# A change to a kernel

A Trainium2 kernel in Tile. Each change is traced through the code before it is run; then its result is given, and at the end why.

## The inputs

From the reference program:

~~~python
D_MODEL = 1024
BATCH = 1
SEQ = 256
DEPTH = 2
HEAD_DIM = 64
SWA_HEADS = 8
SWA_KV_HEADS = 2
SWA_WINDOW = 128
SWA_BLOCK = SWA_WINDOW
RWKV_HEADS = 8
RWKV_DIM = RWKV_HEADS * HEAD_DIM
RWKV_W_LORA = 64
RWKV_A_LORA = 64
RWKV_G_LORA = 128
RWKV_GN_EPS = 64e-5
NSA_HEADS = 16
NSA_KV_HEADS = 4
CMP_LEN = 32
CMP_STRIDE = 16
CMP_HIDDEN = 256
SEL_LEN = 64
N_SEL = 8
NSA_WINDOW = 256
NSA_QBLOCK = 64
N_BRANCH = 3
D_FF = 2816
CONV_WIDTH = 3
NORM_EPS = 1e-6
N_EVEN = (DEPTH + 1) // 2
N_ODD = DEPTH // 2
SWA_Q_COLS = SWA_HEADS * HEAD_DIM
SWA_KV_COLS = SWA_KV_HEADS * HEAD_DIM
SWA_COLS = SWA_Q_COLS + 2 * SWA_KV_COLS
RWKV_SPLITS = (RWKV_DIM, RWKV_DIM, RWKV_DIM, RWKV_W_LORA, RWKV_A_LORA, RWKV_G_LORA)
RWKV_COLS = sum(RWKV_SPLITS)
HY_COLS = SWA_COLS + RWKV_COLS
HY_OUT = SWA_Q_COLS + RWKV_DIM
NSA_KV_COLS = NSA_KV_HEADS * HEAD_DIM
NSA_SPLITS = (NSA_HEADS * HEAD_DIM,) + (NSA_KV_COLS,) * 6 + (NSA_HEADS * N_BRANCH,)
NSA_COLS = sum(NSA_SPLITS)
N_MIXERS = 2
def setup_inputs(seed=0):
    out = dict(first_inputs(seed))
    for name, value in second_inputs(seed + 1).items():
        if name != "x":
            out[name + "_2"] = value
    return out
def setup_inputs(seed=0):
    import zlib
    import numpy as np
    out = dict(_drawn_inputs(seed))
    spreads = {}
    factors = {'swa_sinks': 2.867,
     'rwkv_ln_b': 5.994,
     'nsa_cmp_pos_k': 8.0,
     'ffn_conv_b': 6.701,
     'b_mod_2': 2.996,
     'ssd_conv_b_2': 8.0,
     'ssd_d_2': 8.0,
     'ssd_norm_g_2': 4.263,
     'mla_q_norm_g_2': 8.0,
     'mla_kv_norm_g_2': 8.0,
     'mla_w_uq_2': 2.71,
     'mla_q_head_g_2': 8.0,
     'mla_k_head_g_2': 8.0}
    for name, (base, spread) in spreads.items():
        noise = np.random.default_rng([zlib.crc32(name.encode()), seed]).standard_normal(out[name].shape)
        drawn = base * np.exp(spread * noise) if base else spread * noise
        out[name] = jnp.asarray(drawn.astype(out[name].dtype))
    for name, factor in factors.items():
        out[name] = (out[name] * factor).astype(out[name].dtype)
    return out
~~~

## The kernel

This version passes the check below. Parts that the changes do not touch are left out, as marked.

~~~python
import math
from contextlib import ExitStack
import numpy as np
import concourse.bass as bass
import concourse.tile as tile
from concourse import mybir
F32 = mybir.dt.float32
F32R = mybir.dt.float32r
I32 = mybir.dt.int32
AF = mybir.ActivationFunctionType
ALU = mybir.AluOpType
AX = mybir.AxisListType
PSUM = bass.MemoryType.PSUM
D_MODEL = 1024
T = 256
NC8 = 8
D_FF = 2816
EPS = 1e-6
# ... lines 19 to 24 stand in the diff
    def __init__(self):
        self.parts, self.off, self.n = [], {}, 0
    def add(self, name, a):
        a = np.asarray(a, np.float32).reshape(128, -1)
        self.off[name] = (self.n, a.shape[1])
        self.parts.append(a)
        self.n += a.shape[1]
def make_consts():
# ... lines 33 to 35 left out
    cb.add("ident", np.eye(128))
    same = (p // 64) == (j // 64)
    strict = ((p < j) & same).astype(np.float32)
    incl = ((p <= j) & same).astype(np.float32)
    cb.add("mk", np.concatenate([strict, strict, incl, incl], 1))
# ... lines 41 to 54 left out
    cb.add("negd", np.where(dist >= 0, -dist, NEG))
    b = np.zeros((128, 2, 4, 2, 2, 15), np.float32)
    for qb in range(2):
        t = qb * 128 + np.arange(128)
        for r in range(4):
            for pp in range(2):
                for half in range(2):
# ... lines 62 to 74 left out
class Net:
    def __init__(self, ctx, tc, ins):
        self.tc = tc
        self.nc = tc.nc
        self.ins = ins
        self.cp = ctx.enter_context(tc.tile_pool(name="const", bufs=1))
        self.wp = ctx.enter_context(tc.tile_pool(name="weights", bufs=1))
        self.ap = ctx.enter_context(tc.tile_pool(name="acts", bufs=1))
        self.pp = ctx.enter_context(tc.tile_pool(name="psum", bufs=1, space=PSUM))
# ... lines 84 to 88 left out
    def uid(self, s):
        self.n += 1
        return f"{s}_{self.n}"
    def mm_ps(self):
        return self.pp.tile([128, 512], F32, name=self.uid("mm"), tag="mm", bufs=4)
    def acc_ps(self):
        return self.pp.tile([128, 512], F32, name=self.uid("ac"), tag="acc", bufs=4)
    def t(self, shape, name, dt=F32):
        n = int(np.prod(shape[1:]))
        tag, bufs = next((f"t{m}", b) for m, b in ((16, 24), (64, 12), (128, 8), (256, 12), (257, 2)) if n <= m)
        if n > 128 and n <= 256:
            tag = "k1"
        return self.ap.tile(list(shape), dt, name=self.uid(name), tag=tag, bufs=bufs)
    def k1(self, shape=(128, 256), dt=F32):
        return self.ap.tile(list(shape), dt, name=self.uid("k1"), tag="k1", bufs=12)
    def k2(self, shape=(128, 512)):
        return self.ap.tile(list(shape), F32, name=self.uid("k2"), tag="k2", bufs=5)
    def k4(self, shape=(128, 1024), dt=F32):
        return self.ap.tile(list(shape), dt, name=self.uid("k4"), tag="k4", bufs=K4)
    def u4(self, n):
        return self.ap.tile([128, 4, n], F32R, name=self.uid("u4"), tag="k4", bufs=K4)
    def rw(self, shape=(128, 1024)):
        return self.ap.tile(list(shape), F32, name=self.uid("rw"), tag="rw", bufs=RW)
# ... lines 112 to 119 left out
        self.ident = self.const("ident")
# ... lines 121 to 124 left out
    def more_consts(self):
# ... lines 126 to 128 left out
        for h in range(2):
            s = self.cp.tile([128, 128], F32, name=f"hsel{h}")
            nc.vector.memset(s, 0.0)
            hs = slice(h * 64, h * 64 + 64)
            nc.vector.tensor_copy(s[hs, h * 64:h * 64 + 64], self.const("istk")[hs])
            self.hsel.append(s)
        self.sinks = self.cp.tile([128, 8], F32, name="sinks")
        if "swa_sinks" in self.ins:
            nc.sync.dma_start(self.sinks, self.ins["swa_sinks"].to_broadcast([128, 8]))
    def load_cols(self, items):
# ... lines 139 to 141 left out
        rows = []
# ... lines 143 to 160 left out
        raw = self.wp.tile([128, nk * nc_], F32, name=self.uid("raw"), tag="raw", bufs=NRAW)
        rv = raw.rearrange("p (k c) -> p k c", k=nk)
        for view, ap in parts:
            self.nc.sync.dma_start(view(rv), ap)
        return rv
    def sub(self, v, perm=None, ahead=False):
        nc = self.nc
        a, b = v.shape[1], v.shape[2]
        tile_ = (lambda g: self.ap.tile([128, a * b], F32R, name=self.uid(g), tag="rw", bufs=RW)) if ahead else \
            (lambda g: self.wp.tile([128, a * b], F32R, name=self.uid(g), tag=g, bufs=NHL))
        out = [tile_(g).rearrange("p (a b) -> p a b", a=a) for g in ("hi", "lo")]
        if perm is None:
            nc.scalar.copy(out[0], v)
            nc.vector.tensor_sub(out[1], v, out[0].bitcast(F32))
        else:
            for k in range(a):
                h, l = perm[1](out[0][:, k]), perm[1](out[1][:, k])
                nc.scalar.copy(h, perm[0](v[:, k]))
                nc.vector.tensor_sub(l, perm[0](v[:, k]), h.bitcast(F32))
        return out
    def fm(self, w, ah, al, n=256, p=None):
        p = p if p is not None else self.mm_ps()
        for k in range(8):
            self.mm3(p[:, :n], w[0][:, k], w[1][:, k], ah[k][:, :n], al[k][:, :n], k == 0, k == 7)
        return p
    def fm_first(self, ws, ah, al, n=256):
        ps = [self.mm_ps() for _ in ws]
# ... lines 188 to 199 left out
    def hl(self, n):
# ... lines 201 to 206 left out
        for _ in range(2):
            ts_ = [self.k4([128, per, 256], F32R) for _ in range(m)]
            out.append([ts_[j // per][:, j % per] for j in range(n)])
        return out
    def rstd(self, srcs, D=1024, eps=EPS, ps=None):
        nc = self.nc
        acc = None
        for s in srcs:
            acc = self.add_square(acc, s)
        return self.rstd_of(acc, D, eps, ps)[0]
    def add_square(self, acc, s):
        sq = self.k1()
# ... lines 219 to 223 left out
    def rstd_of(self, acc, D=1024, eps=EPS, ps=None):
        nc = self.nc
        ps = (ps or self.acc_ps)()
        for tt in range(2):
# ... lines 228 to 234 left out
    def spread(self, r, ps=None):
        nc = self.nc
        bc = (ps or self.acc_ps)()
        for tt in range(2):
# ... lines 239 to 245 left out
    def prepare(self):
        self.prep = self.pres.pop(0)() if self.pres else None
# ... lines 248 to 253 left out
            p["uh"] = [tiles[0][c // 4][:, c % 4] for c in range(8)]
            p["ul"] = [tiles[1][c // 4][:, c % 4] for c in range(8)]
# ... lines 256 to 273 left out
        ps = self.fm_first(p["ws"], *a)
# ... lines 275 to 303 left out
        return dict(g=g, shift=shift, ws=[self.sub(raws[i][:, :, cs[j]], ahead=True) for j in range(2) for i in range(2)])
    def ffn(self, x, Wa, Wb, Wd, elem):
# ... lines 306 to 312 left out
        uh, ul, ps0, rb, _ = self.start(x, [raw[:, :, cs[0]] for raw in raws])
# ... lines 314 to 343 left out
        acc = [self.acc_ps() for _ in range(4)]
# ... lines 345 to 353 left out
    def to_out(self, acc, ws, ah, al, first, last):
        n = len(ws)
        order = [(j, m) for m in range(8) for j in range(n)] if last else [(j, m) for j in range(n) for m in range(8)]
        for j, m in order:
            c = slice(m * 128, (m + 1) * 128)
            self.mm3(acc[m // 2][:, (m % 2) * 256:(m % 2) * 256 + 256], ws[j][0][:, 0, c], ws[j][1][:, 0, c], ah[j], al[j],
                     first and j == 0 and m % 2 == 0, last and j == n - 1, skip_group_check=True)
    def pre_conv_ffn(self, layer):
        W = self.ins["ffn_w_up"][layer]
        return self.pre_ffn(self.cols["ffn_pre"][:, layer * 8:layer * 8 + 8], None, W[:, :D_FF], W[:, D_FF:])
    def conv_ffn(self, x, layer):
        nc, ins = self.nc, self.ins
        cw = [self.cols[f"convw{layer}{i}"] for i in range(3)]
        cb = self.cols[f"convb{layer}"]
        W = ins["ffn_w_up"][layer]
# ... lines 369 to 386 left out
        for ins in self.behind:
# ... lines 388 to 401 left out
        for tt in range(2):
# ... lines 403 to 410 left out
    def store_x(self, x, dst):
        nc = self.nc
        for tt in range(2):
# ... lines 414 to 419 left out
            nc.sync.dma_start(dst[tt * 128:(tt + 1) * 128, :], st)
    def first_cols(self):
        self.load_cols([("mix_pre", self.ins["mix_pre_g"].rearrange("l d -> (l d)"), 16)])
    def rwkv_cols(self):
        f = lambda nm, r: self.ins["rwkv_" + nm].rearrange(r + " -> (" + r + ")")
        self.load_cols([("mu", f("mu", "l d"), 14)] + [(nm, f(nm, "l d"), 4) for nm in ("w0", "a0", "k_k", "k_a", "ln_g", "ln_b")]
                       + [("r_k", f("r_k", "l h d"), 4)])
    def other_cols(self):
        ins = self.ins
        f = lambda nm, r: ins[nm].rearrange(r + " -> (" + r + ")")
        it = []
        for nm in ("mix_post", "ffn_pre", "ffn_post"):
            it.append((nm, f(nm + "_g", "l d"), 16))
        for l in range(2):
            it += [(f"convw{l}{i}", ins["ffn_conv_w"][l, i], 22) for i in range(3)]
            it.append((f"convb{l}", ins["ffn_conv_b"][l], 22))
        it.append(("norm_g", f("norm_g_2", "l s d"), 48))
        it += [(f"bmod{l}", ins["b_mod_2"][l], 72) for l in range(2)]
        it += [(f"ssd_cw{i}", ins["ssd_conv_w_2"][0, i], 32) for i in range(5)]
        it += [("ssd_cb", ins["ssd_conv_b_2"][0], 32), ("ssd_ng", ins["ssd_norm_g_2"][0], 16),
               ("mla_qg", ins["mla_q_norm_g_2"][0], 3), ("mla_kg", ins["mla_kv_norm_g_2"][0], 2)]
        self.load_cols(it)
        self.cond(ins["c_2"][0])
        self.ssd_cols()
        self.rope_tables(ins["positions_2"])
    def pre_hybrid(self, layer):
        W = self.ins["hy_w_in"][0]
        raws = [self.chunk(W, 0, 8, 768 + c, 256) for c in (1536, 512)]
        return dict(g=self.cols["mix_pre"][:, layer * 8:layer * 8 + 8],
                    ws=[self.sub(r[:, :, c:c + 128], ahead=True) for r in raws for c in (0, 128)])
    def hybrid(self, x, layer=0):
        nc, ins, col = self.nc, self.ins, self.cols
        W = ins["hy_w_in"][0]
        pair = [slice(0, 128), slice(128, 256)]
        big = lambda: self.k4([128, 4, 256])
        def mixed(j, p, dst):
            z = self.t([128, 257], "zpad")
# ... lines 457 to 466 stand in the diff
        nc.gpsimd.memset(w2p[64:128, :], 0.0)
        nc.gpsimd.memset(a2p[0:64, :], 0.0)
        nc.sync.dma_start(w2p[0:64, :], ins["rwkv_w2"][0])
        nc.sync.dma_start(a2p[64:128, :], ins["rwkv_a2"][0])
        nc.sync.dma_start(g2, ins["rwkv_g2"][0])
        T12, sg = self.k1(), self.k1()
        kT = big()
        mixed(12, ps[0], T12)
        nc.scalar.activation(T12[0:64, :], T12[0:64, :], AF.Tanh)
        for i in range(4):
            mixed(4 + i, ps[2 + i], kT[:, i, :])
        mixed(13, ps[1], sg)
        nc.scalar.activation(sg, sg, AF.Tanh, scale=0.5)
        nc.vector.tensor_scalar(sg, sg, 0.5, 0.5, op0=ALU.mult, op1=ALU.add)
# ... lines 481 to 493 stand in the diff
        kv = self.k4()
        kz = kv[:, :512].rearrange("p (g k) -> p g k", g=2)
# ... lines 496 to 502 stand in the diff
        vz = kv[:, 512:].rearrange("p (t g d) -> p t g d", t=2, g=2)
# ... lines 504 to 512 stand in the diff
        nc.scalar.copy(vz[:, :, 0, 0:64], pv[:, :, 0:64])
# ... lines 514 to 524 stand in the diff
            return [(v, W[k0 * 128:(k0 + 2) * 128, :].rearrange("(k p) c -> p k c", p=128))]
        out = []
        for half in range(2):
# ... lines 528 to 539 stand in the diff
        return [acc[m // 2][:, (m % 2) * 256:(m % 2) * 256 + 256] for m in range(8)]
    def queries(self, W, c0, uh, ul, rb):
        ps = [self.acc_ps() for _ in range(4)]
        perm = (lambda v: v.rearrange("p (h r d) -> p r h d", h=2, r=4), lambda v: v.rearrange("p (r h d) -> p r h d", h=2, r=4))
        for hf in range(2):
            raw = self.chunk(W, hf * 4, 4, c0, 512)
            for k2 in range(2):
                w = self.sub(raw[:, 2 * k2:2 * k2 + 2], perm)
                for k in range(2):
                    kk = hf * 4 + k2 * 2 + k
                    for r in range(4):
                        c = slice(r * 128, (r + 1) * 128)
                        self.mm3(ps[r][:, :256], w[0][:, k, c], w[1][:, k, c], uh[kk], ul[kk], kk == 0, kk == 7)
        q = self.k4([128, 4, 256])
# ... lines 554 to 618 stand in the diff
            cs = slice(c * 128, (c + 1) * 128)
            p = self.mm_ps()
            nc.tensor.matmul(p[:, :256], w2p[:, cs], T12, start=True, stop=True)
            nc.scalar.activation(ld[:, c, :], p[:, :256], AF.Tanh, bias=W0h[:, c:c + 1], scale=0.5)
            nc.tensor.matmul(p[:, 256:], a2p[:, cs], T12, start=True, stop=True)
# ... lines 624 to 657 stand in the diff
    def rwkv_products(self, kap, bt, kt):
# ... lines 659 to 675 stand in the diff
        z = self.k1([128, 2, 128])
        nc.gpsimd.memset(z[0:64, 1, :], 0.0)
        nc.gpsimd.memset(z[64:128, 0, :], 0.0)
        nc.vector.tensor_copy(z[0:64, 0, :], a[0:64, c, ts_])
        nc.scalar.copy(z[64:128, 1, :], a[64:128, c, ts_])
        return z
    def rwkv_inverse(self, Ball):
        nc, C = self.nc, self.const
        fl = lambda a: a.rearrange("p a b -> p (a b)")
        dma = INVQ(nc).dma_start
        Dg = self.k1([128, 16, 16])
        dsc = self.dp.tile([128, 256], F32, name=self.uid("dsc"), tag="dsc", bufs=1)
        for g in range(2):
            for b in range(8):
                bs = slice(b * 16, b * 16 + 16)
                dma(self.lane_ap(dsc, g, b), Ball[g][bs, :, b * 16:b * 16 + 16])
        dma(fl(Dg), dsc)
        Mi = self.k1([128, 16, 16])
        nc.gpsimd.memset(Mi, 0.0)
        nc.gpsimd.memset(fl(Mi)[:, 0:256:17], 1.0)
        for r in range(14, -1, -1):
# ... lines 697 to 699 left out
            nc.vector.tensor_mul(prv, Mi[:, r + 1:16, :].rearrange("p k j -> p j k"),
                                 Dg[:, r, r + 1:16].rearrange("p (o k) -> p o k", o=1).to_broadcast([128, 16, n]))
            t = self.t([128, 16], "Mrow")
            nc.vector.tensor_reduce(t, prv, axis=AX.X, op=ALU.add)
            nc.vector.tensor_sub(Mi[:, r, :], Mi[:, r, :], t)
        Mall = [self.rw([128, 8, 128]) for _ in range(2)]
        for m in Mall:
            nc.gpsimd.memset(m, 0.0)
        msc = self.dp.tile([128, 256], F32, name=self.uid("msc"), tag="msc", bufs=1)
        dma(msc, fl(Mi))
        for g in range(2):
            for b in range(8):
                bs = slice(b * 16, b * 16 + 16)
# ... lines 713 to 718 left out
    def rwkv_rest(self, rT, kT, vT, cum):
        nc, C, col = self.nc, self.const, self.cols
        bon = self.k4([128, 4, 256])
        wc = self.t([128, 4, 4], "wc")
        nc.vector.tensor_copy(wc, cum.rearrange("p c (q s) -> p c q s", s=64)[:, :, :, 63])
        for c in range(4):
            t = self.k1()
            nc.vector.scalar_tensor_tensor(t, rT[:, c, :], col["r_k"][:, c:c + 1], kT[:, c, :], op0=ALU.mult, op1=ALU.mult)
            p = self.mm_ps()
            nc.tensor.matmul(p[:, :256], C("blk"), t, start=True, stop=True)
            nc.vector.tensor_mul(bon[:, c, :], vT[:, c, :], p[:, :256])
        nc.gpsimd.tensor_mul(rT, rT, cum)
        return rT, bon, wc
    def rwkv_heads(self, g, rt, kt, kap, bt, vT, wc, bon, g2, sg, Ball, Ck, Mall, oh, ol):
        nc, C, col, ident = self.nc, self.const, self.cols, self.ident
        blk, istk = C("blk"), C("istk")
        cs = (2 * g, 2 * g + 1)
        fl = lambda a: a.rearrange("p a b -> p (a b)")
        Bo = Ball
        mi = lambda tt, h: (h // 2) * 4 + tt * 2 + h % 2
        V0, R = (self.rw([128, 2, 4, 128]) for _ in range(2))
# ... lines 740 to 743 left out
        for tt in range(2):
            ts_ = slice(tt * 128, (tt + 1) * 128)
            pt = self.mm_ps()
            for ci, c in enumerate(cs):
                nc.tensor.transpose(pt[:, ci * 128:(ci + 1) * 128], vT[:, c, ts_], ident)
                nc.tensor.transpose(pt[:, 256 + ci * 128:384 + ci * 128], kap[:, c, ts_], ident)
            pv = pt.rearrange("p (a c h j) -> p a c h j", a=2, c=2, h=2)
            nc.scalar.copy(V0m[:, tt, :, 0, 64:128], pv[:, 0, :, 0, :])
            nc.vector.tensor_copy(V0m[:, tt, :, 1, 0:64], pv[:, 0, :, 1, :])
            nc.scalar.copy(Rm[:, tt, :, 0, 0:64], pv[:, 1, :, 0, :])
            nc.scalar.copy(Rm[:, tt, :, 1, 64:128], pv[:, 1, :, 1, :])
            p = self.mm_ps()
            for h in range(4):
                nc.tensor.matmul(p[:, h * 128:(h + 1) * 128], Ck[:, mi(tt, h), :], V0[:, tt, h, :], start=True, stop=True)
# ... lines 758 to 777 stand in the diff
            wcb = wc[:, c].rearrange("p (q o) -> p q o", o=1).to_broadcast([128, 4, 64])
            nc.vector.tensor_mul(v4(bkh[:, 0, ci, :]), v4(bt[:, c, :]), wcb)
            nc.vector.tensor_mul(v4(bkh[:, 1, ci, :]), v4(kt[:, c, :]), wcb)
        btz, ktz = (self.rw([128, 2, 4, 128]) for _ in range(2))
        for di, (d, sign) in enumerate(((btz, -1.0), (ktz, 1.0))):
# ... lines 783 to 786 left out
            for tt in range(2):
                for ci in range(2):
                    o = tt * 256 + ci * 128
                    nc.tensor.transpose(pt[:, o:o + 128], bkh[:, di, ci, tt * 128:(tt + 1) * 128], ident)
# ... lines 791 to 799 stand in the diff
                    nc.gpsimd.tensor_scalar(dg[:, q, :], istk, wc[:, c, 2 * tt + q:2 * tt + q + 1], None, op0=ALU.mult)
                for h in range(2):
                    i = ci * 2 + h
                    o = p[:, i * 128:(i + 1) * 128]
                    nc.tensor.matmul(o, Z[:, tt, i, :], btz[:, tt, i, :], start=True, stop=False)
# ... lines 805 to 810 stand in the diff
        sv = S.rearrange("p q (c h) i -> p q c h i", h=2)
        for h, ps_ in ((0, slice(64, 128)), (1, slice(0, 64))):
            for q in range(4):
                nc.gpsimd.tensor_copy(sv[ps_, q, :, h, :], istk[ps_].rearrange("p (o i) -> p o i", o=1).to_broadcast([64, 2, 64]))
        nc.gpsimd.memset(sv[0:64, 0, :, 0, :], 0.0)
        nc.gpsimd.memset(sv[64:128, 0, :, 1, :], 0.0)
        for q in range(1, 4):
            for h in range(2):
                hs = slice(h * 64, h * 64 + 64)
                p = self.mm_ps()
                for ci in range(2):
                    i = ci * 2 + h
                    qp = (q - 1) % 2
                    nc.tensor.matmul(p[hs, ci * 64:(ci + 1) * 64], FH[:, (q - 1) // 2, i, qp * 64:qp * 64 + 64], S[:, q - 1, i, :],
                                     start=True, stop=True)
# ... lines 826 to 831 stand in the diff
                ts_ = slice(tt * 128, (tt + 1) * 128)
                z = self.headz(rt, c, ts_)
                p = self.mm_ps()
                nc.tensor.matmul(p[:, :256], kt[:, c, ts_], fl(z), start=True, stop=True)
                nc.tensor.matmul(p[:, 256:], bt[:, c, ts_], fl(z), start=True, stop=True)
# ... lines 837 to 842 stand in the diff
                ts_ = slice(tt * 128, (tt + 1) * 128)
                p = self.mm_ps()
                for h in range(2):
                    hs = slice(h * 64, h * 64 + 64)
                    i = ci * 2 + h
                    nc.tensor.matmul(p[hs, :128], Z[:, tt, i, h * 64:h * 64 + 64], Gb[:, mi(tt, i), :], start=True, stop=True)
                rp = self.k1([128, 128])
                nc.vector.tensor_add(rp, rt[:, c, ts_], p[:, :128])
                p = self.mm_ps()
                for h in range(2):
                    hs = slice(h * 64, h * 64 + 64)
                    i = ci * 2 + h
                    o = p[hs, :128]
                    vs = slice(64 - h * 64, 128 - h * 64)
                    nc.tensor.matmul(o, Z[:, tt, i, vs], Gb[:, mi(tt, i), :], start=True, stop=False, skip_group_check=True)
                    nc.tensor.matmul(o, V0[:, tt, i, vs], Gk[:, mi(tt, i), :], start=False, stop=False, skip_group_check=True)
                for q in range(2):
# ... lines 860 to 865 stand in the diff
            sq = self.k1()
            nc.scalar.activation(sq, y, AF.Square)
            p = self.mm_ps()
            nc.tensor.matmul(p[:, :256], blk, sq, start=True, stop=True)
            vr = self.k1()
            nc.vector.tensor_scalar(vr, p[:, :256], 1.0 / 64, 64e-5, op0=ALU.mult, op1=ALU.add)
            nc.scalar.activation(vr, vr, AF.Ln)
            nc.scalar.activation(vr, vr, AF.Exp, scale=-0.5)
            nc.vector.tensor_mul(y, y, vr)
            nc.vector.tensor_scalar(y, y, col["ln_g"][:, c:c + 1], col["ln_b"][:, c:c + 1], op0=ALU.mult, op1=ALU.add)
            nc.gpsimd.tensor_add(y, y, bon[:, c, :])
            p = self.mm_ps()
# ... lines 878 to 883 stand in the diff
    def tok_major(self, parts, ah, al, cols):
        ps = [[self.acc_ps()[:, :c.stop - c.start] for c in cols] for _ in range(2)]
        mm = self.nc.tensor.matmul
        for k0, (wh, wl) in parts:
            for k in range(wh.shape[1]):
                a = k0 + k
                for tt in range(2):
                    ts_ = slice(tt * 128, (tt + 1) * 128)
                    for o, c in zip(ps[tt], cols):
                        mm(o, ah[a][:, ts_], wh[:, k, c], start=a == 0, stop=False)
                        mm(o, ah[a][:, ts_], wl[:, k, c], start=False, stop=False)
                        mm(o, al[a][:, ts_], wh[:, k, c], start=False, stop=a == 7)
        return ps
    def pre_nsa(self, layer):
        raws = [self.chunk(self.ins["nsa_w_in"][0], 0, 8, 1024 + i * 256, 256) for i in range(2)]
        return dict(g=self.cols["mix_pre"][:, layer * 8:layer * 8 + 8],
                    ws=[self.sub(r[:, :, c:c + 128], ahead=True) for r in raws for c in (0, 128)])
    def nsa(self, x, layer=1):
        nc, ins, col = self.nc, self.ins, self.cols
        W = ins["nsa_w_in"][0]
        pair = [slice(0, 128), slice(128, 256)]
        raw = self.chunk(W, 0, 8, 1024 + 512, 256)
        uh, ul, ps, rb, r = self.start(x, [raw[:, :, c] for c in pair])
        cmp_ = [self.k4([128, 4, 256]) for _ in range(2)]
        for i in range(2):
            for j in range(2):
                t = self.k1()
                nc.vector.tensor_mul(t, rb, ps[2 * i + j][:, :256])
                for par in range(2):
                    src = t[par * 64:par * 64 + 64]
                    nc.scalar.copy(cmp_[i][0:64, 2 * j + par, :], src)
                    nc.vector.tensor_copy(cmp_[i][64:128, 2 * j + par, 0:255], src[:, 1:256])
        kz = []
        for i in range(2):
            if i:
                raw = self.chunk(W, 0, 8, 1024 + 512 + i * 512, 256)
# ... lines 920 to 922 left out
            for j in range(2):
                p = self.fm(self.sub(raw[:, :, pair[j]]), uh, ul) if i else ps[4 + j]
                for h in range(2):
                    hs = slice(h * 64, h * 64 + 64)
# ... lines 927 to 929 left out
        vz = []
# ... lines 931 to 933 left out
        for i in range(2):
            c0 = 1024 + 768 + i * 512
# ... lines 936 to 953 left out
        qT = [self.queries(W, pp * 512, uh, ul, rb) for pp in range(2)]
        oh, ol = self.hl(8)
        for qb in range(2):
# ... lines 957 to 965 left out
        for half in range(2):
# ... lines 967 to 969 left out
    def compress(self, cmp_):
        nc, ins = self.nc, self.ins
# ... lines 972 to 976 left out
        for i, nm in enumerate("kv"):
# ... lines 978 to 984 left out
            X = self.k4([128, 16, 4, 16])
# ... lines 986 to 1007 left out
            po = self.mm_ps()
# ... lines 1009 to 1026 left out
    def nsa_cmp(self, qb, qT, kcz, gates):
        nc, C = self.nc, self.const
        s = self.k1([128, 16, 15])
        bias = C("cmpb").rearrange("p (q h c) -> p q h c", q=2, c=15)[:, qb]
# ... lines 1031 to 1040 left out
        mx = self.t([128, 16], "cmx")
        nc.vector.tensor_reduce(mx, s, axis=AX.X, op=ALU.max)
# ... lines 1043 to 1045 left out
        den = self.t([128, 16], "cden")
        nc.vector.tensor_reduce(den, s, axis=AX.X, op=ALU.add)
        nc.vector.tensor_scalar(den, den, 0.5, None, op0=ALU.max)
# ... lines 1049 to 1054 left out
        pt = self.mm_ps()
# ... lines 1056 to 1060 left out
    def nsa_unit(self, qb, pp, r2, q, kz, vz, gates, pcT, VC, oh, ol):
        nc, C = self.nc, self.const
        nk = 128 * (qb + 1)
        nb = qb + 1
        negd = C("negd")
        qs = slice(qb * 128, (qb + 1) * 128)
        gv = gates[:, qb, :].rearrange("p (c h r b) -> p c r h b", c=2, h=2, r=4)[:, pp, 2 * r2:2 * r2 + 2]
        probs = []
        for br in range(2):
# ... lines 1070 to 1079 left out
            nm = self.t([128, 2, 2], "nm")
            nc.vector.tensor_reduce(nm, s[:, :, :, :nk], axis=AX.X, op=ALU.max)
            nc.vector.tensor_scalar(nm, nm, -1.0, None, op0=ALU.mult)
            den = self.t([128, 2, 2], "den")
            for ri in range(2):
                for h in range(2):
                    nc.scalar.activation(s[:, ri, h, :nk], s[:, ri, h, :nk], AF.Exp, bias=nm[:, ri, h:h + 1],
                                         accum_out=den[:, ri, h:h + 1])
# ... lines 1088 to 1093 left out
        for ri in range(2):
# ... lines 1095 to 1121 left out
        nc.scalar.activation(th, c, AF.Tanh, scale=0.5)
# ... lines 1123 to 1128 left out
        W = self.ins["w_mod_2"][layer]
# ... lines 1130 to 1171 left out
        nc, ins = self.nc, self.ins
        sub = 2 * i
# ... lines 1174 to 1189 left out
        W = self.ins["ssd_w_in_2"][0]
# ... lines 1191 to 1195 left out
        raw = self.ssd_bc(0)
        return dict(g=gs, shift=sh, ws=ws + [self.sub(raw[:, :, c:c + 128], ahead=True) for c in (0, 128)])
    def ssd(self, x, layer=0):
        nc, ins, col = self.nc, self.ins, self.cols
        C = self.const
        W = ins["ssd_w_in_2"][0]
        Wo = ins["ssd_w_out_2"][0]
        gs, sh = self.prep["g"], self.prep["shift"]
        pair = [slice(0, 128), slice(128, 256)]
        raw = self.chunk(W, 0, 8, 2048, 256)
        uh, ul, ps0, rb, _ = self.start(x, [raw[:, :, c] for c in pair])
# ... lines 1207 to 1216 left out
        hs = slice(64, 128)
        dt, ex, cu = self.k1(), self.k1(), self.k1()
        bias, alog = self.dtcols[:, 0:1], self.dtcols[:, 1:2]
# ... lines 1220 to 1240 left out
        acc = []
# ... lines 1242 to 1377 left out
        nc, ins, col = self.nc, self.ins, self.cols
# ... lines 1379 to 1390 left out
        nc, C = self.nc, self.const
# ... lines 1392 to 1397 left out
        for tt in range(2):
# ... lines 1399 to 1417 left out
        ins, scale = self.ins, float(np.float32(96 ** -0.5))
# ... lines 1419 to 1421 left out
        for i, nm in enumerate("qk"):
# ... lines 1423 to 1428 left out
        two = lambda a: a.rearrange("p (o d) -> p o d", o=1).to_broadcast([128, 2, 16])
# ... lines 1430 to 1437 left out
        return dict(g=gs, shift=sh, ws=[self.sub(r[:, :, c:c + 128], ahead=True) for r in raws for c in (0, 128)])
    def mla(self, x, layer=1):
        nc, ins, col = self.nc, self.ins, self.cols
        W = ins["mla_w_in_2"][0]
        raw = self.chunk(W, 0, 8, 512, 160)
        uh, ul, ps, rb, _ = self.start(x, [raw[:, :, c:c + 128] for c in (0, 32)])
# ... lines 1444 to 1466 left out
        pt = self.mm_ps()
        for tt in range(2):
# ... lines 1469 to 1489 left out
        oh, ol = self.hl(8)
# ... lines 1491 to 1493 left out
        for tt in range(2):
# ... lines 1495 to 1585 left out
        acc = []
# ... lines 1587 to 1595 left out
        gens = {}
# ... lines 1597 to 1643 left out
    arrays, ins = {}, {}
# ... lines 1645 to 1648 left out
        ins[name] = nc.dram_tensor(f"in_{name}_dram", a.shape, mybir.dt.from_np(a.dtype), kind="ExternalInput").ap()
# ... lines 1650 to 1654 left out
~~~

## The check

Each version is built for the chip and then run in the instruction-level simulator with its race detector on. The run must end, and the outputs must be finite and agree with the reference within bounds. A version can fail by a data race, a semaphore race, a deadlock, NaN or inf, wrong values, a read of memory that it has not written, or a refusal by the build. The simulator fills memory that was never written with NaN and refuses most reads of bytes that still belong to an earlier tile. Tile gives a tile its slot at its first write; tiles of one tag take their slots in the order in which the code first writes them, while other ready work may be reordered; a deadlock over slots is found when the kernel is built.

## Change 1, to the kernel above

~~~diff
--- before.py
+++ after.py
@@ -19,6 +19,7 @@
 NEG = -1.0e30
 NRAW, NHL, K4, RW, NU = 3, 4, 13, 10, 11
 INVQ = lambda nc: nc.sync
+HY_ORDER = "shhshshshshshshshsh" + "hs" * 30 + "HSc" + "o" + "gggg" + "go" * 30 + "GO"
 MLA_ORDER = "suxsuvoxvo"
 SSD_FIRST, SSD_ORDER, SSD_LAST = "pppffqqpqpqpqee", "qppqpqppopqoqee", "qqqoqoq"
 class CB:
@@ -457,10 +458,12 @@
             nc.gpsimd.memset(z[:, 0:1], 0.0)
             nc.vector.tensor_mul(z[:, 1:257], rb, p[:, :256])
             d = self.k1()
-            nc.gpsimd.tensor_sub(d, z[:, 0:256], z[:, 1:257])
-            nc.vector.scalar_tensor_tensor(dst, d, col["mu"][:, j:j + 1], z[:, 1:257], op0=ALU.mult, op1=ALU.add)
+            nc.scalar.mul(d, z[:, 1:257], nmu[:, j:j + 1])
+            nc.vector.scalar_tensor_tensor(dst, z[:, 0:256], col["mu"][:, j:j + 1], d, op0=ALU.mult, op1=ALU.add)
         raw = self.chunk(W, 0, 8, 768 + 768, 256)
         uh, ul, ps, rb, _ = self.start(x, [raw[:, :, c] for c in pair])
+        nmu = self.t([128, 14], "nmu")
+        nc.vector.tensor_scalar(nmu, col["mu"], -1.0, 1.0, op0=ALU.mult, op1=ALU.add)
         wa = self.k4()
         w2p, a2p = wa[:, :512], wa[:, 512:]
         g2 = self.k2()
@@ -481,13 +484,13 @@
         def two(base, dst, c0):
             raw = self.chunk(W, 0, 8, 768 + (base + c0) * 128, 256)
             for i in range(2):
-                mixed(base + c0 + i, self.fm(self.sub(raw[:, :, pair[i]]), uh, ul), dst[:, c0 + i, :])
+                mixed(base + c0 + i, self.fm(self.sub(raw[:, :, pair[i]]), uh, ul, p=self.acc_ps()), dst[:, c0 + i, :])
         kap, bt, kt, cum = self.rwkv_keys(kT, T12, w2p, a2p)
         Ball, Ck = self.rwkv_products(kap, bt, kt)
         rT, vT = big(), big()
         two(8, vT, 0)
+        two(8, vT, 2)
         Mall = self.rwkv_inverse(Ball)
-        two(8, vT, 2)
         two(0, rT, 0)
         two(0, rT, 2)
         qT = self.queries(W, 0, uh, ul, rb)
@@ -496,7 +499,7 @@
         nc.gpsimd.memset(kz[0:64, 1, :], 0.0)
         nc.gpsimd.memset(kz[64:128, 0, :], 0.0)
         raw = self.chunk(W, 0, 8, 512, 256)
-        p = self.fm(self.sub(raw[:, :, pair[0]]), uh, ul)
+        p = self.fm(self.sub(raw[:, :, pair[0]]), uh, ul, p=self.acc_ps())
         for g in range(2):
             gs = slice(g * 64, g * 64 + 64)
             nc.vector.scalar_tensor_tensor(kz[gs, g, :], p[gs, :256], 0.125, rb[gs], op0=ALU.mult, op1=ALU.mult)
@@ -504,9 +507,9 @@
         nc.gpsimd.memset(vz[:, :, 0, 64:128], 0.0)
         nc.gpsimd.memset(vz[:, :, 1, 0:64], 0.0)
         vf = self.k1()
-        p = self.fm(self.sub(raw[:, :, pair[1]]), uh, ul)
+        p = self.fm(self.sub(raw[:, :, pair[1]]), uh, ul, p=self.acc_ps())
         nc.vector.tensor_mul(vf, rb, p[:, :256])
-        pt = self.mm_ps()
+        pt = self.acc_ps()
         for tt in range(2):
             nc.tensor.transpose(pt[:, tt * 128:(tt + 1) * 128], vf[:, tt * 128:(tt + 1) * 128], self.ident)
         pv = pt[:, :256].rearrange("p (t c) -> p t c", t=2)
@@ -514,11 +517,37 @@
         nc.scalar.copy(vz[:, :, 1, 64:128], pv[:, :, 64:128])
         rt, bon, wc = self.rwkv_rest(rT, kT, vT, cum)
         oh, ol = self.hl(8)
-        self.other_cols()
-        self.swa(qT, kz, vz, oh, ol)
-        for g in range(2):
-            self.rwkv_heads(g, rt, kt, kap, bt, vT, wc, bon, g2, sg, Ball[g], Ck[g], Mall[g], oh, ol)
-        m = self.out_proj(oh, ol, ins["hy_w_out"][0], self.swa_rows)
+        acc, units = [], [self.swa(i // 2, i % 2, qT, kz, vz, oh, ol) for i in range(4)]
+        def swas():
+            next(units[0])
+            for i, u in enumerate(units):
+                yield
+                if i < 3:
+                    next(units[i + 1])
+                for _ in u:
+                    yield
+        def outs():
+            acc.extend(self.acc_ps() for _ in range(4))
+            for k0 in range(0, 8, 2):
+                raw = self.out_rows(ins["hy_w_out"][0], k0, self.swa_rows)
+                if k0 == 6:
+                    self.prepare()
+                for js in [(0,), (1,)] if k0 < 6 else [(0, 1)]:
+                    self.to_out(acc, [self.sub(raw[:, i:i + 1, :]) for i in js], [oh[k0 + i] for i in js],
+                                [ol[k0 + i] for i in js], k0 == 0 and js[0] == 0, k0 == 6)
+                    yield
+        gens = dict(h=self.rwkv_heads(0, rt, kt, kap, bt, vT, wc, bon, g2, sg, Ball[0], Ck[0], Mall[0], oh, ol),
+                    g=self.rwkv_heads(1, rt, kt, kap, bt, vT, wc, bon, g2, sg, Ball[1], Ck[1], Mall[1], oh, ol),
+                    s=swas(), o=outs())
+        for c in HY_ORDER:
+            if c == "c":
+                self.other_cols()
+            elif c.isupper():
+                for _ in gens[c.lower()]:
+                    pass
+            else:
+                next(gens[c], None)
+        m = [acc[m // 2][:, (m % 2) * 256:(m % 2) * 256 + 256] for m in range(8)]
         self.postnorm_add(x, m, col["mix_post"][:, layer * 8:layer * 8 + 8])
     def swa_rows(self, W, k0, v):
         if k0 >= 4:
@@ -528,12 +557,15 @@
             r0 = half * 256 + k0 * 64
             out.append((v[half * 64:(half + 1) * 64], W[r0:r0 + 128, :].rearrange("(k d) c -> d k c", d=64)))
         return out
+    def out_rows(self, W, k0, rows):
+        raw = self.wp.tile([128, 2048], F32, name=self.uid("raw"), tag="raw", bufs=NRAW).rearrange("p (k c) -> p k c", k=2)
+        for view, ap in rows(W, k0, raw):
+            self.nc.sync.dma_start(view, ap)
+        return raw
     def out_proj(self, oh, ol, W, rows, nk=8):
         acc = [self.acc_ps() for _ in range(4)]
         for k0 in range(0, nk, 2):
-            raw = self.wp.tile([128, 2048], F32, name=self.uid("raw"), tag="raw", bufs=NRAW).rearrange("p (k c) -> p k c", k=2)
-            for view, ap in rows(W, k0, raw):
-                self.nc.sync.dma_start(view, ap)
+            raw = self.out_rows(W, k0, rows)
             if k0 == nk - 2:
                 self.prepare()
             self.to_out(acc, [self.sub(raw[:, j:j + 1, :]) for j in range(2)], oh[k0:k0 + 2], ol[k0:k0 + 2], k0 == 0, k0 == nk - 2)
@@ -554,65 +586,68 @@
         for r in range(4):
             self.nc.vector.tensor_mul(q[:, r, :], rb, ps[r][:, :256])
         return q
-    def swa(self, qT, kz, vz, oh, ol):
+    def swa(self, qb, r2, qT, kz, vz, oh, ol):
         nc, C = self.nc, self.const
         negd = C("negd_swa")
-        for qb in range(2):
-            nk = 128 * (qb + 1)
-            nb = qb + 1
-            for r2 in range(2):
-                s = self.rw([128, 2, 2, 256])
-                sinks = self.sinks.rearrange("p (h r) -> p r h", h=2)[:, 2 * r2:2 * r2 + 2, :]
-                for ri in range(2):
-                    r = 2 * r2 + ri
-                    ps = self.mm_ps()
-                    nc.tensor.matmul(ps[:, :2 * nk].rearrange("p (h k) -> p h k", h=2), qT[:, r, qb * 128:(qb + 1) * 128],
-                                     kz[:, :, 0:nk], start=True, stop=True)
-                    for half in range(2):
-                        nc.vector.scalar_tensor_tensor(s[:, ri, half, :nk], negd[:, 256 - nk:], 2.0 ** -(half * 4 + r + 1),
-                                                       ps[:, half * nk:(half + 1) * nk], op0=ALU.mult, op1=ALU.add)
-                mx = self.t([128, 2, 2], "mx")
-                nc.vector.tensor_reduce(mx, s[:, :, :, :nk], axis=AX.X, op=ALU.max)
-                nc.vector.tensor_tensor(mx, mx, sinks, op=ALU.max)
-                nm = self.t([128, 2, 2], "nm")
-                nc.vector.tensor_scalar(nm, mx, -1.0, None, op0=ALU.mult)
-                den = self.t([128, 2, 2], "den")
-                for ri in range(2):
-                    for h in range(2):
-                        nc.scalar.activation(s[:, ri, h, :nk], s[:, ri, h, :nk], AF.Exp, bias=nm[:, ri, h:h + 1],
-                                             accum_out=den[:, ri, h:h + 1])
-                es = self.t([128, 2, 2], "es")
-                nc.vector.tensor_sub(es, sinks, mx)
-                nc.scalar.activation(es, es, AF.Exp)
-                nc.vector.tensor_add(den, den, es)
-                nc.vector.reciprocal(den, den)
-                for ri in range(2):
-                    r = 2 * r2 + ri
-                    for h in range(2):
-                        nc.vector.tensor_scalar(s[:, ri, h, :nk], s[:, ri, h, :nk], den[:, ri, h:h + 1], None, op0=ALU.mult)
-                    pt = self.mm_ps()
-                    for half in range(2):
-                        for kb in range(nb):
-                            i = half * nb + kb
-                            nc.tensor.transpose(pt[:, i * 128:(i + 1) * 128], s[:, ri, half, kb * 128:(kb + 1) * 128], self.ident)
-                    pT = self.k2()
-                    nc.scalar.copy(pT[:, :2 * nk], pt[:, :2 * nk])
-                    po = self.mm_ps()
-                    for half in range(2):
-                        for kb in range(nb):
-                            i = half * nb + kb
-                            nc.tensor.matmul(po[:, :128], vz[:, kb, half, :], pT[:, i * 128:(i + 1) * 128],
-                                             start=i == 0, stop=i == 2 * nb - 1)
-                    qs = slice(qb * 128, (qb + 1) * 128)
-                    nc.scalar.copy(oh[r][:, qs], po[:, :128])
-                    nc.vector.tensor_sub(ol[r][:, qs], po[:, :128], oh[r][:, qs].bitcast(F32))
+        nk = 128 * (qb + 1)
+        nb = qb + 1
+        s = self.wp.tile([128, 1024], F32, name=self.uid("sw"), tag="hi", bufs=NHL).rearrange("p (r h k) -> p r h k", r=2, h=2)
+        sinks = self.sinks.rearrange("p (h r) -> p r h", h=2)[:, 2 * r2:2 * r2 + 2, :]
+        for ri in range(2):
+            r = 2 * r2 + ri
+            ps = self.acc_ps()
+            nc.tensor.matmul(ps[:, :2 * nk].rearrange("p (h k) -> p h k", h=2), qT[:, r, qb * 128:(qb + 1) * 128],
+                             kz[:, :, 0:nk], start=True, stop=True)
+            for half in range(2):
+                nc.vector.scalar_tensor_tensor(s[:, ri, half, :nk], negd[:, 256 - nk:], 2.0 ** -(half * 4 + r + 1),
+                                               ps[:, half * nk:(half + 1) * nk], op0=ALU.mult, op1=ALU.add)
+        mx = self.t([128, 2, 2], "mx")
+        nc.vector.tensor_reduce(mx, s[:, :, :, :nk], axis=AX.X, op=ALU.max)
+        nc.vector.tensor_tensor(mx, mx, sinks, op=ALU.max)
+        nm = self.t([128, 2, 2], "nm")
+        nc.vector.tensor_scalar(nm, mx, -1.0, None, op0=ALU.mult)
+        den = self.t([128, 2, 2], "den")
+        for ri in range(2):
+            for h in range(2):
+                nc.scalar.activation(s[:, ri, h, :nk], s[:, ri, h, :nk], AF.Exp, bias=nm[:, ri, h:h + 1],
+                                     accum_out=den[:, ri, h:h + 1])
+        es = self.t([128, 2, 2], "es")
+        nc.vector.tensor_sub(es, sinks, mx)
+        nc.scalar.activation(es, es, AF.Exp)
+        nc.vector.tensor_add(den, den, es)
+        nc.vector.reciprocal(den, den)
+        for ri in range(2):
+            for h in range(2):
+                nc.vector.tensor_scalar(s[:, ri, h, :nk], s[:, ri, h, :nk], den[:, ri, h:h + 1], None, op0=ALU.mult)
+        yield
+        for ri in range(2):
+            r = 2 * r2 + ri
+            pt = self.acc_ps()
+            for half in range(2):
+                for kb in range(nb):
+                    i = half * nb + kb
+                    nc.tensor.transpose(pt[:, i * 128:(i + 1) * 128], s[:, ri, half, kb * 128:(kb + 1) * 128], self.ident)
+            pT = self.k2()
+            nc.scalar.copy(pT[:, :2 * nk], pt[:, :2 * nk])
+            yield
+            po = self.acc_ps()
+            for half in range(2):
+                for kb in range(nb):
+                    i = half * nb + kb
+                    nc.tensor.matmul(po[:, :128], vz[:, kb, half, :], pT[:, i * 128:(i + 1) * 128],
+                                     start=i == 0, stop=i == 2 * nb - 1)
+            qs = slice(qb * 128, (qb + 1) * 128)
+            nc.scalar.copy(oh[r][:, qs], po[:, :128])
+            nc.vector.tensor_sub(ol[r][:, qs], po[:, :128], oh[r][:, qs].bitcast(F32))
+            yield
     def rwkv_keys(self, kT, T12, w2p, a2p):
         nc, C, col = self.nc, self.const, self.cols
         big = lambda: self.k4([128, 4, 256])
-        W0h = self.t([128, 4], "w0h")
-        A0h = self.t([128, 4], "a0h")
+        W0h, A0h, kas, kab = (self.t([128, 4], nm) for nm in ("w0h", "a0h", "kas", "kab"))
         nc.vector.tensor_scalar(W0h, col["w0"], 0.5, None, op0=ALU.mult)
         nc.vector.tensor_scalar(A0h, col["a0"], 0.5, None, op0=ALU.mult)
+        nc.vector.tensor_scalar(kas, col["k_a"], 0.5, None, op0=ALU.mult)
+        nc.vector.tensor_scalar(kab, col["k_a"], -0.5, 1.0, op0=ALU.mult, op1=ALU.add)
         ld, am, kk, cum, bt = big(), big(), big(), big(), big()
         k2 = -0.5 * math.exp(-0.5)
         for c in range(4):
@@ -624,34 +659,28 @@
             nc.scalar.activation(am[:, c, :], p[:, 256:], AF.Tanh, bias=A0h[:, c:c + 1], scale=0.5)
             nc.vector.tensor_scalar(ld[:, c, :], ld[:, c, :], k2, k2, op0=ALU.mult, op1=ALU.add)
             nc.vector.tensor_tensor_scan(cum[:, c, :], C("scanm"), ld[:, c, :], 0.0, op0=ALU.mult, op1=ALU.add)
-        sss = []
+        ss = bt
         for c in range(4):
             sq = self.k1()
-            nc.vector.tensor_scalar(kk[:, c, :], kT[:, c, :], col["k_k"][:, c:c + 1], None, op0=ALU.mult)
-            nc.scalar.activation(sq, kk[:, c, :], AF.Square)
+            nc.scalar.activation(sq, kT[:, c, :], AF.Square, scale=col["k_k"][:, c:c + 1])
             p = self.mm_ps()
             nc.tensor.matmul(p[:, :256], C("blk"), sq, start=True, stop=True)
-            ss = self.k1()
-            nc.vector.tensor_scalar(ss, p[:, :256], 1e-24, None, op0=ALU.max)
-            sss.append(ss)
-        for c in range(4):
-            nc.scalar.activation(sss[c], sss[c], AF.Ln)
-        for c in range(4):
-            nc.scalar.activation(sss[c], sss[c], AF.Exp, scale=-0.5)
-            nc.vector.tensor_mul(kk[:, c, :], kk[:, c, :], sss[c])
-        nc.gpsimd.tensor_sub(ld, cum, ld)
-        nc.vector.tensor_scalar(bt, am, 0.5, 0.5, op0=ALU.mult, op1=ALU.add)
-        nc.vector.tensor_mul(bt, bt, kk)
-        nc.vector.tensor_scalar(am, am, 0.5, -0.5, op0=ALU.mult, op1=ALU.add)
-        for c in range(4):
-            nc.vector.tensor_scalar(am[:, c, :], am[:, c, :], col["k_a"][:, c:c + 1], 1.0, op0=ALU.mult, op1=ALU.add)
-        nc.gpsimd.tensor_mul(kT, kT, am)
+            nc.vector.tensor_scalar(ss[:, c, :], p[:, :256], 1e-24, None, op0=ALU.max)
+        nc.vector.tensor_sub(ld, cum, ld)
+        nc.scalar.activation(ss, ss, AF.Ln)
+        nc.scalar.activation(ss, ss, AF.Exp, scale=-0.5)
         nc.scalar.activation(ld, ld, AF.Exp)
-        nc.vector.tensor_mul(kk, kk, ld)
-        wi = am
+        wi = self.k4([128, 4, 256])
         nc.scalar.activation(wi, cum, AF.Exp, scale=-1.0)
         nc.scalar.activation(cum, cum, AF.Exp)
-        nc.vector.tensor_mul(bt, bt, wi)
+        for c in range(4):
+            nc.vector.scalar_tensor_tensor(kk[:, c, :], kT[:, c, :], col["k_k"][:, c:c + 1], ss[:, c, :], op0=ALU.mult, op1=ALU.mult)
+        nc.vector.scalar_tensor_tensor(bt, am, 1.0, kk, op0=ALU.add, op1=ALU.mult)
+        nc.vector.tensor_mul(kk, kk, ld)
+        nc.vector.scalar_tensor_tensor(bt, bt, 0.5, wi, op0=ALU.mult, op1=ALU.mult)
+        for c in range(4):
+            nc.vector.tensor_scalar(am[:, c, :], am[:, c, :], kas[:, c:c + 1], kab[:, c:c + 1], op0=ALU.mult, op1=ALU.add)
+        nc.vector.tensor_mul(kT, kT, am)
         kt = ld
         nc.vector.tensor_mul(kt, kT, wi)
         return kk, bt, kt, cum
@@ -659,17 +688,20 @@
         nc, C = self.nc, self.const
         fl = lambda a: a.rearrange("p a b -> p (a b)")
         Ball, Ck = [self.rw([128, 8, 128]) for _ in range(2)], [self.rw([128, 8, 128]) for _ in range(2)]
-        for c in range(4):
-            for tt in range(2):
-                ts_ = slice(tt * 128, (tt + 1) * 128)
-                z = self.headz(kap, c, ts_)
-                p = self.mm_ps()
-                nc.tensor.matmul(p[:, :256], bt[:, c, ts_], fl(z), start=True, stop=True)
-                nc.tensor.matmul(p[:, 256:], kt[:, c, ts_], fl(z), start=True, stop=True)
-                m0 = (c % 2) * 4 + tt * 2
-                ms = slice(m0, m0 + 2)
-                nc.vector.tensor_mul(fl(Ball[c // 2][:, ms]), p[:, :256], C("mk")[:, :256])
-                nc.vector.tensor_mul(fl(Ck[c // 2][:, ms]), p[:, 256:], C("mk")[:, :256])
+        for c in range(0, 4, 2):
+            zs = {}
+            for a, dst in ((bt, Ball), (kt, Ck)):
+                for cc in (c, c + 1):
+                    p = self.mm_ps()
+                    for tt in range(2):
+                        ts_ = slice(tt * 128, (tt + 1) * 128)
+                        if a is bt:
+                            zs[cc, tt] = self.headz(kap, cc, ts_)
+                        nc.tensor.matmul(p[:, tt * 256:tt * 256 + 256], a[:, cc, ts_], fl(zs[cc, tt]), start=True, stop=True)
+                    ms = slice((cc % 2) * 4, (cc % 2) * 4 + 4)
+                    nc.vector.tensor_mul(dst[c // 2][:, ms].rearrange("p (t a) b -> p t (a b)", t=2),
+                                         p.rearrange("p (t n) -> p t n", t=2),
+                                         C("mk")[:, :256].rearrange("p (o n) -> p o n", o=1).to_broadcast([128, 2, 256]))
         return Ball, Ck
     def headz(self, a, c, ts_):
         nc = self.nc
@@ -758,20 +790,22 @@
             pv = p.rearrange("p (c h j) -> p c h j", c=2, h=2)
             nc.scalar.copy(Rm[:, tt, :, 0, 64:128], pv[:, :, 0, 64:128])
             nc.scalar.copy(Rm[:, tt, :, 1, 0:64], pv[:, :, 1, 0:64])
+            yield
         Z = self.rw([128, 2, 4, 128])
         for it in range(4):
             for tt in range(2):
                 src = R[:, tt]
                 if it:
-                    p = self.acc_ps()
+                    p = self.mm_ps()
                     for h in range(4):
                         nc.tensor.matmul(p[:, h * 128:(h + 1) * 128], Bo[:, mi(tt, h), :], Z[:, tt, h, :], start=True, stop=True)
                     src = self.k2([128, 4, 128])
                     nc.vector.tensor_sub(fl(src), fl(R[:, tt]), p)
-                p = self.acc_ps()
+                p = self.mm_ps()
                 for h in range(4):
                     nc.tensor.matmul(p[:, h * 128:(h + 1) * 128], Mall[:, mi(tt, h), :], src[:, h, :], start=True, stop=True)
                 nc.scalar.copy(fl(Z[:, tt]), p)
+                yield
         bkh = self.rw([128, 2, 2, 256])
         for ci, c in enumerate(cs):
             v4 = lambda a: a.rearrange("p (q s) -> p q s", s=64)
@@ -791,9 +825,10 @@
             pv = pt.rearrange("p (t h j) -> p t h j", t=2, h=4)
             nc.scalar.mul(dv[0:64, :, :, 0, :], pv[0:64], sign)
             nc.vector.tensor_scalar(dv[64:128, :, :, 1, :], pv[64:128], sign, None, op0=ALU.mult)
+            yield
         FH = self.rw([128, 2, 4, 128])
         for tt in range(2):
-            p = self.acc_ps()
+            p = self.mm_ps()
             for ci, c in enumerate(cs):
                 dg = self.t([128, 2, 64], "dgw")
                 for q in range(2):
@@ -805,6 +840,7 @@
                     nc.tensor.matmul(o, V0[:, tt, i, :], ktz[:, tt, i, :], start=False, stop=False)
                     nc.tensor.matmul(o, self.hsel[h], fl(dg), start=False, stop=True)
             nc.scalar.copy(fl(FH[:, tt]), p)
+            yield
         S = self.rw([128, 4, 4, 64])
         Sb = self.rw([128, 4, 2, 128])
         nc.gpsimd.memset(Sb, 0.0)
@@ -826,6 +862,7 @@
                 pv = p[hs, :128].rearrange("p (c i) -> p c i", c=2)
                 nc.scalar.copy(sv[hs, q, :, h, :], pv)
                 nc.vector.tensor_copy(Sb[hs, q, :, h * 64:h * 64 + 64], pv)
+            yield
         Gk, Gb = (self.rw([128, 8, 128]) for _ in range(2))
         for ci, c in enumerate(cs):
             for tt in range(2):
@@ -837,6 +874,7 @@
                 ms = slice(ci * 4 + tt * 2, ci * 4 + tt * 2 + 2)
                 nc.vector.tensor_mul(fl(Gk[:, ms]), p[:, :256], C("mk")[:, 256:])
                 nc.vector.tensor_mul(fl(Gb[:, ms]), p[:, 256:], C("mb")[:, 256:])
+                yield
         for ci, c in enumerate(cs):
             y = self.k1()
             for tt in range(2):
@@ -860,6 +898,7 @@
                     qs = slice(q * 64, q * 64 + 64)
                     nc.tensor.matmul(p[:, qs], Sb[:, 2 * tt + q, ci, :], rp[:, qs], start=False, stop=True, skip_group_check=True)
                 nc.scalar.copy(y[:, ts_], p[:, :128])
+                yield
             p = self.mm_ps()
             nc.tensor.matmul(p[:, :256], blk, y, start=True, stop=True)
             nc.vector.scalar_tensor_tensor(y, p[:, :256], -1.0 / 64, y, op0=ALU.mult, op1=ALU.add)
@@ -878,6 +917,7 @@
             nc.tensor.matmul(p[:, :256], g2[:, c * 128:(c + 1) * 128], sg, start=True, stop=True)
             nc.vector.tensor_mul(y, y, p[:, :256])
             self.split(y, oh[4 + c], ol[4 + c])
+            yield
     @staticmethod
     def lane_ap(t, g, b):
         return t[g * 64 + b * 8:g * 64 + b * 8 + 8].rearrange("m (i j) -> i m j", i=16)
~~~

### Trace

1. Hunks in order.
 - `HY_ORDER`: a string that drives four generators h, g, s, o.
 - `mixed`: uses `nmu` (t16 tile), a ScalarE multiply and one VectorE op.
 - `two`, the K/V projections and `pt`: move from tag mm to tag acc (4 bufs each).
 - `rwkv_inverse`: now after both halves of vT.
 - `hybrid` tail: generator driver, `outs` with four acc tiles held, `prepare()` inside `outs`.
 - `out_rows`: factored out of `out_proj`.
 - `swa`: generator per (qb, r2); its score tile moves from rw to hi; PSUM moves to acc.
 - `rwkv_keys`: algebra rewritten, `ss = bt`, extra k4 tile `wi`.
 - `rwkv_products`: two tt per mm bank.
 - `rwkv_heads`: acc becomes mm, yields added; `queries` is untouched.

2. `mixed`: old value is mu*(prev-cur)+cur. New value is mu*prev + (1-mu)*cur, with `nmu` = -mu+1. `nmu` is written after `start` and before the first `mixed(12, ...)`, which is later in the code. `nmu[:, j:j+1]` with j up to 13 fits 14 columns. The identity holds.

3. `rwkv_keys`: is bt still the same? Old: bt = (0.5am+0.5)*kk*wi. New: (am+1)*kk, then *0.5*wi. Equal. Old kT factor: (0.5am-0.5)*ka+1 = am*(0.5ka) + (1-0.5ka), which matches `kas` and `kab`. `ss` occupies bt until kk is formed for all c; bt is overwritten only afterwards, with Tile ordering the write after those reads. `kk` uses kT before kT is scaled. `bt` uses kk before `kk *= ld`, as before. k4 count: uh/ul 4, kT, wa, ld, am, kk, cum, bt, wi = 12 of 13. It fits.

4. `rwkv_products`: each p holds tt=0 at columns 0:256 and tt=1 at 256:512, 2 KiB, one bank. Each matmul is its own start/stop group on disjoint columns and nothing accumulates across them, so a cleared bit harms nothing. `ms` = (cc%2)*4 .. +4 matches the old m0 layout. k1 holds four headz tiles per pair of c. Closed.

5. `swa` units: `next(units[0])`, then each next unit starts while one is live, so two hi tiles are live of NHL = 4, and no `sub` is interleaved with s. acc tiles there are short-lived. `S` empties s before `c` and the first `o`, so the four acc tiles of `outs` meet no swa tile. Closed.

6. Counting yields of `rwkv_heads`: V0/R loop 2; `it` loop 4*2 = 8 (total 10); btz/ktz loop 2 (12); FH 2 (14); S loop q=1..3, 3 (17); Gk/Gb 4 (21); output part, per ci, 2 for tt plus 1 after `self.split(y, oh[4 + c], ol[4 + c])`, 6 (27). For g=1, `cs` = (2, 3), so oh[6] is written on resume 24 and oh[7] on resume 27.

7. Counting yields of `outs`: k0 = 0, 2, 4 give two each (6); k0 = 6 gives `[(0, 1)]`, one. The seventh resume therefore calls `self.prepare()` and the `to_out` for oh[6], oh[7].

8. When is that seventh resume? After "HSc", `o` is resume 1 and "gggg" takes g to 4. In `"go" * 30`, pair n takes g to 4+n and o to 1+n. Pair 6: g at 10, o at 7. So `prepare()` and the reads of oh[6], oh[7] are issued while g has only finished the `it` loop. First trip (o=1, k0=0) reads oh[0], ready from swa. Middle trip (o=5, k0=4) reads oh[4], written by h and complete through "H". Only the last trip is early: nothing in the string waits for g.

9. What does `prepare()` take? In the hybrid layer the next block's pre function ends in `ws=[self.sub(raws[i][:, :, cs[j]], ahead=True) for j in range(2) for i in range(2)]`. `ahead` makes hi and lo tiles in tag "rw": 4*2 = 8 tiles, with RW = 10. They are read by `fm_first(p["ws"], *a)` in the next block's `start`, after `postnorm_add`. (The contents of `pres` are left out; the `pre_conv_ffn` definition shows this form, and the printed `pre_hybrid` and `pre_nsa` also take four ahead subs.)

10. rw slots at g = 10: Ball, Ck, Mall, R of group 1 have had their last reads. V0 (needed in FH and the output part) and Z (the same) stay. 2 + 8 = 10: the tag is full. Resume 11 of g writes `bkh = self.rw([128, 2, 2, 256])`, an eleventh tile, followed by btz, ktz, FH, S, Sb, Gk, Gb.

11. Could an ahead tile be freed before bkh, since the early `to_out` does not depend on g? Its consumers are matmuls into `ps = [self.mm_ps() for _ in ws]`, mm tiles that the code writes after g's mm tiles. The FH stage's `p = self.mm_ps()` is fed by btz and ktz, which come from bkh. Tiles of one tag are first written in code order, so `fm_first`'s mm tiles stand behind FH's mm tile, which stands behind bkh, which waits for an ahead tile that `fm_first` must read. V0 and Z cannot go either, because FH reads both. The cycle is closed: rw slot → `fm_first` → mm order → FH → bkh → rw slot. The k1 tiles of the add and norm after `hybrid` are likewise behind g's later `self.k1` tiles.

12. Is the same true of h? With group 0, the other group's Ball, Ck, Mall (3) plus V0, Z, FH, S, Sb, Gk, Gb make 10, exactly RW; no ahead tile exists then. It fits, so the trouble is in the g/o interleave only.

13. Second finding from step 8: `to_out` at k0 = 6 reads columns of the oh/ol tiles that group 1 has not yet written in code order. Were the build to succeed, those matmuls would take unwritten bytes. This is met only in the simulator.

14. Weighing: the slot cycle holds on every schedule and is found while the kernel is built, ahead of any simulated read. The unwritten oh[6]/oh[7] read ranks second. The forecast is a build-time deadlock over the rw slots.

Verdict before the run: it deadlocks (chance of passing: 3 in 100).

### Result

The version deadlocked.

~~~text
DeadlockException: Deadlock detected!
Tile rw_449_2304 (needed by I-2305, InstTensorTensor from kernel.py::813) is waiting for a slot of tag 'rw' of pool 'acts' (bufs=10); all of that tag's slots are held by hi_437_2232, hi_439_2236, hi_441_2240, hi_443_2244, lo_438_2233, lo_440_2237, lo_442_2241, lo_444_2245, rw_395_1954, rw_401_1990.
Tile raw_591_3008 (needed by I-3009, InstDMACopy from kernel.py::165) is waiting for a slot of tag 'raw' of pool 'weights' (bufs=3); all of that tag's slots are held by raw_536_2649, raw_537_2651, raw_581_2939.
If the tiles on a line above must be live at the same time, raise bufs= for their tag or give some of them another tag.
  line 1691, in kernel: with tile.TileContext(nc) as tc:
~~~

## Trying a fix

Steps 8 to 11 found it: `rw_449_2304`, likely `bkh`, waits while eight ahead tiles (`hi_437` to `lo_444`), `rw_395` and `rw_401` hold the 10 slots. `raw_591` likely waits downstream. Resume 7 of `o` must follow `G`; limiting the pairs also cures step 13.

~~~diff
--- before.py
+++ after.py
@@ -20,5 +20,5 @@
 NRAW, NHL, K4, RW, NU = 3, 4, 13, 10, 11
 INVQ = lambda nc: nc.sync
-HY_ORDER = "shhshshshshshshshsh" + "hs" * 30 + "HSc" + "o" + "gggg" + "go" * 30 + "GO"
+HY_ORDER = "shhshshshshshshshsh" + "hs" * 30 + "HSc" + "o" + "gggg" + "go" * 5 + "GO"
 MLA_ORDER = "suxsuvoxvo"
 SSD_FIRST, SSD_ORDER, SSD_LAST = "pppffqqpqpqpqee", "qppqpqppopqoqee", "qqqoqoq"
~~~

Five pairs leave `o` at resume 6, whose reads end at oh[5], written by group 0. `G` then writes oh[6] and oh[7] and makes the last reads of its rw tiles before `O` calls `prepare()`. No count grows. The remaining risk is a fault that the build deadlock hid: an acc tile in a left-out line of `rwkv_heads` while `outs` holds four, or a numeric or race fault in the rewritten parts. That weighs less than the closed slot cycle. Chance of passing: 80 in 100.

The patched version passed the check.

The run confirms that five "go" pairs before "GO" let the build finish and the check pass; the patched version was not run on a chip. The patch cures the fault for the check. It gives up only interleaving of `o`'s last trip, whose `to_out` needs oh[6] and oh[7] anyway. The waiting tile is `bkh`: line 813, named in the message, is the first `tensor_mul` into it in the changed file. That the raw line is downstream remains a reading, partly of left-out lines, untested alone.

## Why change 1 failed

Tiles of one tag share its slots, and a slot returns only after the last use of its tile. Tiles allocated ahead for a later block must therefore not take slots that unfinished code still needs, when the readers of those tiles can only run after that code. Before the change, `hybrid` ran both `rwkv_heads` calls to their end before `out_proj` reached `self.prepare()`, so group 1 had already written all its rw tiles.

On a chip. The build stops while the instructions are being ordered, so no program exists and nothing reaches a chip.

The trace in hindsight. The trace's forecast was right. Steps 8 to 10 decided it, and the uids support the tile: the two subs of `o`'s resume 7 take 445 to 448, so the next is `bkh`. Step 12 is false in "make 10, exactly RW": FH and S have their last printed reads in the q loop, before Gk and Gb, so with the three group 1 tiles the printed need there is 8 (V0, Z, Sb, Gk, Gb added). Step 9 rested on the left-out `pres` and pre function; the message settles the four ahead subs by listing eight hi and lo tiles. Step 11's mm and k1 route remains likely. Step 13's early read of oh[6] and oh[7] was never simulated; the patched version does not have it.

To carry over. When generators are interleaved by an order string, count each one's resumes up to the point where it allocates long-lived tiles or reads another's output. At each later allocation under the same tag, add those tiles to the new tile and to the tiles that the unfinished generator still has to read, and compare the sum with the tag's `bufs`.
